# A change to a kernel

A Trainium2 kernel in Tile. Each change is traced through the code before it is run; then its result is given, and at the end why.

## The inputs

From the reference program:

~~~python
D_MODEL = 1024
BATCH = 1
SEQ = 512
DEPTH = 2
DEC_BATCH = 1
DEC_SEQ = 32
PAST_LEN = 512
CHUNK = 64
N_EVEN = (DEPTH + 1) // 2
N_ODD = DEPTH // 2
MIX_WIDTH = D_MODEL
SB_WIDTH = MIX_WIDTH // 2
SB_HEAD_DIM = 64
N_SB_HEADS = SB_WIDTH // SB_HEAD_DIM
SB_SCALE = SB_HEAD_DIM ** -0.5
Q_BLOCK = 128
D_RNN = MIX_WIDTH // 2
N_LRU_BLOCKS = 8
LRU_BLOCK = D_RNN // N_LRU_BLOCKS
CONV_W = 4
LRU_C = 8.0
IN_WIDTH = 3 * SB_WIDTH + 2 * D_RNN
POOL_WINDOWS = (2, 4, 8, 16)
N_POOL_GROUPS = len(POOL_WINDOWS)
POOL_GROUP = D_MODEL // N_POOL_GROUPS
POOL_BUF = max(POOL_WINDOWS) - 1
D_FF = -(-8 * D_MODEL // (3 * 256)) * 256
EPS = 1e-6
kernel_name = "stickbreak_rglru_pool_streaming_step"
_drawn_inputs = setup_inputs
def setup_inputs(seed: int = 0) -> dict:
    key = jax.random.key(seed)
    ks = jax.random.split(key, 32)
    def nrm(k, shape, scale=1.0):
        return jax.random.normal(k, shape, jnp.float32) * scale
    a0 = jax.random.uniform(ks[14], (N_EVEN, D_RNN), jnp.float32, minval=0.9, maxval=0.999) ** (1.0 / LRU_C)
    return {
        "x_prompt": nrm(ks[0], (BATCH, SEQ, D_MODEL)),
        "x_sample": nrm(ks[1], (DEC_BATCH, DEC_SEQ, D_MODEL)),
        "cache_sb_k": nrm(ks[2], (N_EVEN, DEC_BATCH, PAST_LEN, N_SB_HEADS, SB_HEAD_DIM)),
        "cache_sb_v": nrm(ks[3], (N_EVEN, DEC_BATCH, PAST_LEN, N_SB_HEADS, SB_HEAD_DIM)),
        "state_lru_h": nrm(ks[4], (N_EVEN, DEC_BATCH, D_RNN), 0.5),
        "state_lru_conv": nrm(ks[5], (N_EVEN, DEC_BATCH, CONV_W - 1, D_RNN)),
        "state_pool": nrm(ks[6], (N_ODD, DEC_BATCH, POOL_BUF, D_MODEL)),
        "hyb_w_in": nrm(ks[7], (N_EVEN, D_MODEL, IN_WIDTH), D_MODEL ** -0.5),
        "hyb_conv_w": nrm(ks[8], (N_EVEN, CONV_W, D_RNN), CONV_W ** -0.5),
        "hyb_conv_b": nrm(ks[9], (N_EVEN, D_RNN), 0.01),
        "hyb_rg_w": nrm(ks[10], (N_EVEN, N_LRU_BLOCKS, LRU_BLOCK, LRU_BLOCK), LRU_BLOCK ** -0.5),
        "hyb_rg_b": nrm(ks[11], (N_EVEN, D_RNN), 0.01),
        "hyb_ig_w": nrm(ks[12], (N_EVEN, N_LRU_BLOCKS, LRU_BLOCK, LRU_BLOCK), LRU_BLOCK ** -0.5),
        "hyb_ig_b": nrm(ks[13], (N_EVEN, D_RNN), 0.01),
        "hyb_lambda": jnp.log(a0) - jnp.log1p(-a0),
        "hyb_w_out": nrm(ks[15], (N_EVEN, MIX_WIDTH, D_MODEL), MIX_WIDTH ** -0.5),
        "pool_w": nrm(ks[16], (N_ODD, N_POOL_GROUPS, POOL_GROUP, POOL_GROUP), POOL_GROUP ** -0.5),
        "pool_scale": 1.0 + nrm(ks[17], (N_ODD, D_MODEL), 0.1),
        "norm_mix": 1.0 + nrm(ks[18], (DEPTH, D_MODEL), 0.1),
        "norm_ffn": 1.0 + nrm(ks[19], (DEPTH, D_MODEL), 0.1),
        "ffn_gate": nrm(ks[20], (DEPTH, D_MODEL, D_FF), D_MODEL ** -0.5),
        "ffn_up": nrm(ks[21], (DEPTH, D_MODEL, D_FF), D_MODEL ** -0.5),
        "ffn_down": nrm(ks[22], (DEPTH, D_FF, D_MODEL), D_FF ** -0.5),
        "norm_final": 1.0 + nrm(ks[23], (D_MODEL,), 0.1),
    }
def setup_inputs(seed=0):
    import zlib
    import numpy as np
    out = dict(_drawn_inputs(seed))
    spreads = {}
    factors = {'hyb_rg_b': 8.0, 'hyb_ig_b': 8.0}
    for name, (base, spread) in spreads.items():
        noise = np.random.default_rng([zlib.crc32(name.encode()), seed]).standard_normal(out[name].shape)
        drawn = base * np.exp(spread * noise) if base else spread * noise
        out[name] = __import__('jax').numpy.asarray(drawn.astype(out[name].dtype))
    for name, factor in factors.items():
        out[name] = (out[name] * factor).astype(out[name].dtype)
    return out
~~~

## The kernel

This version passes the check below. Parts that the changes do not touch are left out, as marked.

~~~python
import math
from contextlib import ExitStack
import concourse.bass as bass
import concourse.tile as tile
from concourse import mybir
from concourse.masks import make_identity
from concourse._compat import with_exitstack
F32 = mybir.dt.float32
F32R = mybir.dt.float32r
AF = mybir.ActivationFunctionType
ALU = mybir.AluOpType
P = 128
NS, NP = 32, 512
T = NS + NP
HN = T // 2
HALVES = ((0, slice(0, HN)), (1, slice(HN, T)))
LAST = (slice(0, NS + 256), slice(NS + 256, T))
D = 1024
KD = D // P
NH, DH = 8, 64
DR = 512
DFF = 2816
EPS = 1e-6
LT = 547
WINDOWS = (2, 4, 8, 16)
@with_exitstack
def kernel_body(
    ctx: ExitStack,
    tc: tile.TileContext,
    x_prompt, x_sample, cache_k, cache_v, st_h, st_conv, st_pool,
# ... lines 31 to 33 left out
):
    nc = tc.nc
    ve, ac, gp, pe = nc.vector, nc.scalar, nc.gpsimd, nc.tensor
    cst = ctx.enter_context(tc.tile_pool(name="cst", bufs=1))
    big = ctx.enter_context(tc.tile_pool(name="big", bufs=1))
    s2 = ctx.enter_context(tc.tile_pool(name="s2", bufs=2))
# ... lines 40 to 42 left out
    def opened(name, side, bufs=1):
# ... lines 44 to 47 left out
    hg, hp = opened("hp", "right")
    wg, wp = opened("wp", "right", 3)
    uid = [0]
    def nm(s):
        uid[0] += 1
        return f"{s}_{uid[0]}"
    def accp():
        return pacc.tile([P, 2, 512], F32, tag="acc", name=nm("acc"))
    def small(t="sm"):
        return psm.tile([P, 512], F32, tag=t, name=nm(t))
    turn = {"sA": 0, "sB": 0}
    def scr(t):
        i = turn[t] % 3 + 3 * (t == "sB")
        turn[t] += 1
        return sl.tile([P, 1024], F32, tag=f"w{i}", name=nm(t))
    rr = lambda ap: ap.bitcast(F32R)
    def half(ap):
        return ap.rearrange("p (a b) -> p a b", a=2)
    nosync = mybir.DependencyInfo(mybir.DependencyClass.NoSync, mybir.DependencyReason.DATA)
    phases = [[], []]
    def phase(table):
        ins = ac.preload_act_table_set(table).ins
        for p in phases[1]:
            tc.add_manual_dep(ins, p.name, nosync, reason="table")
        phases[0], phases[1] = [ins], []
    def act(*a, **k):
        i = ac.activation(*a, **k).ins
        for p in phases[0]:
            tc.add_manual_dep(i, p.name, nosync, reason="table")
# ... lines 77 to 88 stand in the diff
    make_identity(nc, ident)
    ones = cst.tile([P, P], F32, name="ones")
    gp.memset(ones, 1.0)
    eps = cst.tile([P, 1], F32, name="eps")
    gp.memset(eps, EPS)
    vec = cst.tile([96, P], F32, name="vec")
    flat = lambda a, r: a.rearrange(r, p=P)
    for r0, n, src in (
        (0, 16, flat(norm_mix, "l (k p) -> (l k) p")),
        (16, 16, flat(norm_ffn, "l (k p) -> (l k) p")),
        (32, 8, flat(norm_final, "(k p) -> k p")),
# ... lines 100 to 103 left out
        (72, 4, flat(ig_b[0], "(k p) -> k p")),
        (76, 4, flat(lam[0], "(k p) -> k p")),
        (80, 4, flat(st_h[0, 0], "(k p) -> k p")),
        (84, 12, flat(st_conv[0, 0], "i (k p) -> (i k) p")),
    ):
        gp.dma_start(vec[r0 : r0 + n], src)
    m01 = cst.tile([P, NS], F32, name="m01")
    gp.memset(m01, 1.0)
    for j in range(4):
        gp.affine_select(m01[32 * j : 32 * j + 32], m01[32 * j : 32 * j + 32], pattern=[[-1, NS]],
                         compare_op=ALU.is_gt, fill=0.0, base=0, channel_multiplier=1)
# ... lines 115 to 123 stand in the diff
        raw = wp.tile([P, 8, P], F32, tag="raw", name=nm("raw"))
        nc.sync.dma_start(raw[:, :nk], src.rearrange("(k p) m -> p k m", p=P))
        hi = wp.tile([P, 8, P], F32R, tag="whi", name=nm("whi"))
        ac.activation(hi[:, :nk], raw[:, :nk], AF.Copy)
        lo = wp.tile([P, 8, P], F32R, tag="wlo", name=nm("wlo"))
        ve.tensor_tensor(lo[:, :nk], raw[:, :nk], hi[:, :nk].bitcast(F32), op=ALU.subtract)
        return hi, lo
    def mm3(ps, w, wi, xh, xl, first, last, parts):
        wh, wl = w
        seq = [(wh, xh), (wh, xl), (wl, xh)]
        for j, (a, b) in enumerate(seq):
            for h, s in parts:
                pe.matmul(ps[:, h, : s.stop - s.start], lhsT=a[:, wi, :], rhs=b[:, s],
                          start=first and j == 0, stop=last and j == 2)
    def gemm_steps(ps, src, xh, xl, order=None, parts=HALVES):
# ... lines 139 to 141 left out
        def one(pos, j, i):
            if j == 0:
                w[0] = load_w(src[pos * P : (pos + step) * P, :], step)
            mm3(ps, w[0], i, xh[pos + i], xl[pos + i], pos + j == 0, pos + j == n - 1, parts)
        return [lambda a=(pos, j, i): one(*a)
                for pos in range(0, n, step) for j, i in enumerate(order or range(step))]
    def gemm(*a, **k):
        for f in gemm_steps(*a, **k):
            f()
    x = big.tile([P, KD, T], F32, name="x")
    def finish_rs(ss, parts):
        rt = s2.tile([P, 8], F32, tag="rt", name=nm("rt"), bufs=1)
        for r, c0, c1 in parts:
            act(rt[r, c0:c1], ss[r, c0:c1], AF.Sqrt, bias=eps[r], scale=1.0 / D)
            ve.reciprocal(rt[r, c0:c1], rt[r, c0:c1])
        return rt
    def spread(r, rt, ts):
        pb = small(), small()
        for t, s in enumerate(ts):
            n = s.stop - s.start
            o = pb[0][:, P * t : P * t + n] if t < 4 else pb[1][:, :n]
            pe.transpose(o, rt[:n, t : t + 1].to_broadcast([n, P]), ident[:n, :n])
        ac.activation(r[:, ts[0].start : ts[3].stop], pb[0], AF.Copy)
        ac.activation(r[:, ts[4]], pb[1][:, : ts[4].stop - ts[4].start], AF.Copy)
    class Norm:
        def __init__(self, gcol):
            self.gcol = gcol
            self.xh, self.xl = [], []
            self.acc = s2.tile([P, T + NS], F32, tag="nacc", name=nm("nacc"), bufs=1)[:, :T]
        def square(self, k):
            if k == 0:
                ac.activation(self.acc, x[:, k], AF.Square)
            else:
                t = s2.tile([P, T + NS], F32, tag="nsq", name=nm("nsq"), bufs=1)[:, :T]
                ac.activation(t, x[:, k], AF.Square)
                ve.tensor_add(self.acc, self.acc, t)
        def tiles(self, k):
            return [lp.tile([P, T], F32R, tag=f"x{p}{k}", name=nm("x" + p)) for p in "hl"]
        def split(self, k, f=None):
            g = col(self.gcol + k)
            h, l = self.tiles(k)
            (f or ac.activation)(h, x[:, k], AF.Copy, scale=g)
            ve.scalar_tensor_tensor(l, x[:, k], g, h.bitcast(F32), op0=ALU.mult, op1=ALU.subtract)
            self.xh.append(h)
            self.xl.append(l)
        def add(self, k):
            self.split(k)
            self.square(k)
        def rs_tok(self, parts):
            phase("sqrt_and_others")
            pr = small()
            sl = []
            for r0, c, a in parts:
                o = (slice(r0, r0 + a.shape[1]), c, c + 1)
                pe.matmul(pr[o[0], c : c + 1], lhsT=a, rhs=ones[:, 0:1], start=True, stop=True)
                sl.append(o)
            return finish_rs(pr, [(slice(0, P), 0, 4)] + sl[4:])
        def rs(self):
            r = self.r = s2.tile([P, T], F32, tag="rs", name=nm("rs"), bufs=1)
            ts = [slice(P * t, min(T, P * (t + 1))) for t in range(5)]
            rt = self.rs_tok([(0, t, self.acc[:, s]) for t, s in enumerate(ts)])
            return lambda: spread(r, rt, ts)
    class Norm2(Norm):
        def tiles(self, k):
            b = fb(k, "xs")
            return rr(b[:, :T]), rr(b[:, T:])
    class Forms(Norm):
# ... lines 209 to 212 left out
        def tmp(self, i):
            b = hp.tile([P, T], F32, tag=f"h{'hl'[i % 2]}{self.t0 + i // 2}", name=nm("tmp"))
            return b[:, :HN], b[:, HN:]
# ... lines 216 to 225 left out
        def put(self, n, j, src, scale=None):
            h, l = [t[:, j] for t in self.form(n)]
            if scale is None:
                ac.activation(h, src, AF.Copy)
                ve.tensor_tensor(l, src, h.bitcast(F32), op=ALU.subtract)
            else:
                ac.activation(h, src, AF.Copy, scale=scale)
                ve.scalar_tensor_tensor(l, src, scale, h.bitcast(F32), op0=ALU.mult, op1=ALU.subtract)
        def add(self, k):
            j, g = k % 4, col(self.gcol + k)
            x0, x1 = x[:, k, :HN], x[:, k, HN:]
            if k < 4:
# ... lines 238 to 241 left out
                ve.tensor_tensor(d, x0, x1, op=ALU.subtract)
                self.put("n1", j, d, g)
            else:
                d, g0 = self.d[j], col(self.gcol + j)
                (t, q), (r, _) = self.tmp(2 + 2 * (j % 3)), self.tmp(3 + 2 * (j % 3))
                ac.activation(t, x1, AF.Copy, scale=g)
                ve.scalar_tensor_tensor(q, d, g0, t, op0=ALU.mult, op1=ALU.add)
                self.put("n2", j, q, -1.0)
                self.put("b21", j, x0, g)
                ve.scalar_tensor_tensor(r, x[:, j, HN:], g0, t, op0=ALU.mult, op1=ALU.subtract)
                self.put("t3", j, r, -1.0)
                ve.scalar_tensor_tensor(q, x0, g, q, op0=ALU.mult, op1=ALU.subtract)
# ... lines 254 to 256 left out
    class LateForms(Forms):
        def block(self, k, h):
# ... lines 259 to 263 left out
            return [t[:, HN * (j % 2) : HN * (j % 2 + 1)] for t in self.f["b12", j - j % 2]]
        def tmp2(self, i):
            return [hp.tile([P, T], F32R if i > 3 else F32, tag=f"h{p}{i}", name=nm("tmp")) for p in "hl"]
        def add(self, k, at):
            gk, (j, i) = col(self.gcol + k), (k % 4, k % 4 // 2)
            bs = [(x[:, k, s], *self.block(k, h)) for h, s in HALVES]
            for src, h, _ in bs:
                ac.activation(h, src, AF.Copy, scale=gk)
            sq = self.acc if k == 0 else hp.tile([P, T], F32, tag=f"h{'hl'[k % 2]}0", name=nm("nsq"))
            ac.activation(sq, x[:, k], AF.Square)
            def low():
                for src, h, l in bs:
                    ve.scalar_tensor_tensor(l, src, gk, h.bitcast(F32), op0=ALU.mult, op1=ALU.subtract)
# ... lines 277 to 283 left out
            if k < 4:
                h, l = [b[:, j] for b in self.form("n1")]
                at(1, lambda: ve.tensor_tensor(d, x[:, k, :HN], x[:, k, HN:], op=ALU.subtract))
                at(2, lambda: ac.activation(h, d, AF.Copy, scale=gk))
                at(3, lambda: ve.scalar_tensor_tensor(l, d, gk, h.bitcast(F32), op0=ALU.mult, op1=ALU.subtract))
            else:
                at(1, lambda: ac.activation(t, x[:, k, HN:], AF.Copy, scale=gk))
        def sum(self, n, i, at):
            g = lambda k: col(self.gcol + k)
            d, t, q = [b[i] for b in (self.d, self.t, self.q)]
            o = d if n == "t3" else q
            h, l = [b[:, 2 * i : 2 * i + 2] for b in self.form(n)]
            def value():
                for j in range(2):
                    k = 2 * i + j
                    if n == "n2":
                        ve.scalar_tensor_tensor(q[:, j], d[:, j], g(k), t[:, j], op0=ALU.mult, op1=ALU.add)
                    elif n == "t3":
                        ve.scalar_tensor_tensor(d[:, j], x[:, k, HN:], g(k), t[:, j], op0=ALU.mult, op1=ALU.subtract)
                    else:
                        ve.scalar_tensor_tensor(q[:, j], x[:, 4 + k, :HN], g(4 + k), q[:, j], op0=ALU.mult, op1=ALU.subtract)
# ... lines 305 to 339 stand in the diff
        gp.memset(t, 0.0)
        wv = src[0].rearrange("(c two) i o -> two i c o", two=2)
        gp.dma_start(t[0:64, :, 0:64], wv[0])
        gp.dma_start(t[64:128, :, 64:128], wv[1])
    sp = cst.tile([P, 4], F32, name="sp")
    lq_ = cst.tile([P, 4], F32, name="lq_")
    ly = cst.tile([P, 4], F32, name="ly")
    ly2 = cst.tile([P, 4], F32, name="ly2")
    lam4 = cols[:, 76:80]
    phase("exp_and_others")
    ac.activation(lq_, lam4, AF.Abs)
    act(lq_, lq_, AF.Exp, scale=-1.0)
    ve.tensor_scalar(ly, lq_, 2.0, None, op0=ALU.add)
# ... lines 353 to 355 left out
    ve.tensor_scalar(lq_, ly2, 1.0 / 17, 1.0 / 15, op0=ALU.mult, op1=ALU.add)
    for n in (13, 11, 9, 7, 5, 3, 1):
        ve.tensor_mul(lq_, lq_, ly2)
        ve.tensor_scalar(lq_, lq_, 1.0 / n, None, op0=ALU.add)
    ve.tensor_mul(lq_, lq_, ly)
    ve.tensor_scalar(ly2, lam4, -1.0, 0.0, op0=ALU.mult, op1=ALU.max)
    ve.scalar_tensor_tensor(sp, lq_, 2.0, ly2, op0=ALU.mult, op1=ALU.add)
    spm4 = cst.tile([P, 4], F32, name="spm4")
    ve.tensor_scalar(spm4, sp, -4.0, None, op0=ALU.mult)
    sp2 = cst.tile([P, 4], F32, name="sp2")
    ve.tensor_scalar(sp2, sp, 2.0, None, op0=ALU.mult)
# ... lines 367 to 382 stand in the diff
            ve.scalar_tensor_tensor(Y[:, :LT], U[:, i : i + LT], col(48 + 4 * i + c), Y[:, :LT],
# ... lines 384 to 389 stand in the diff
            for s, e in ((0, 274), (274, LT)):
                pg = small("z" if s else "sm")
                pe.matmul(pg[:, : e - s], lhsT=bd[:, c, :], rhs=Y[:, s:e], start=True, stop=True)
                act(dst[:, s:e], pg[:, : e - s], AF.Tanh, bias=gb[:, gi + c : gi + c + 1], scale=0.5)
        ve.scalar_tensor_tensor(ti[:, :LT], ti[:, :LT], 1.0, Y[:, :LT], op0=ALU.add, op1=ALU.mult)
# ... lines 395 to 414 stand in the diff
            pe.transpose(pst[:8, P * c : P * (c + 1)], stt[:, c, :], ident)
        sto = s2.tile([P, 512], F32, tag="wt", name="sto")
        ve.tensor_copy(sto[:8], pst[:8])
        gp.dma_start(h_p[0], sto[0:1])
# ... lines 419 to 428 stand in the diff
    kcT = []
    def cached_k(p):
        pk = small()
        for t in range(4):
            o = 512 * (t % 2) + P * p
            pe.transpose(pk[:, P * t : P * (t + 1)], kraw[t // 2][:, o : o + P], ident)
# ... lines 435 to 442 stand in the diff
    def stick(w, f):
        n = w.shape[1]
        r = f[:, ::-1]
        ve.tensor_tensor_scan(r, r, r, 1.0, op0=ALU.mult, op1=ALU.min)
        ve.tensor_mul(w[:, : n - 1], w[:, : n - 1], f[:, 1:n])
    def unit_z(p, i):
        N = P * (i + 1)
        wt, ft = scr("sA"), scr("sB")
        for r in range(2):
            s = slice(64 * r, 64 * r + 64)
            zp = small("z")
            if i:
                (qh, ql), (kh, kl) = parts["q", p], parts["k", p]
                for j, (a, b) in enumerate(((qh, kh), (ql, kh), (qh, kl))):
# ... lines 457 to 460 left out
            act(f, zp[:, :N], AF.Sigmoid, scale=-1.0)
# ... lines 462 to 467 left out
    def unit_t(p, i, r):
        N = P * (i + 1)
        pw = small()
        for j in range(i + 1):
            pe.transpose(pw[:, P * j : P * (j + 1)], wts[p, i][:, r * N + P * j : r * N + P * (j + 1)], ident)
        wt = s2.tile([P, 512], F32, tag="wt", name=nm("wt"))
        ac.activation(wt[:, :N], pw[:, :N], AF.Copy)
        wts[p, i, r] = wt
    def unit_o(p, i):
        po = small()
# ... lines 478 to 481 left out
        d = slice(NS + P * i, NS + P * (i + 1))
        ac.activation(mh[p][:, d], po[:, :P], AF.Copy)
        ve.tensor_tensor(ml[p][:, d], po[:, :P], mh[p][:, d].bitcast(F32), op=ALU.subtract)
    wts = {}
    def k_tok(p):
        pk = small()
        for t in range(4):
            pe.transpose(pk[:, P * t : P * (t + 1)], kT[p][:, NS + P * t : NS + P * (t + 1)], ident)
        ko = big.tile([P, 512], F32, tag="ko", name=nm("ko"))
        ac.activation(ko, pk, AF.Copy)
        nc.sync.dma_start(k_p[0, 0].rearrange("(t p) h d -> p t (h d)", p=P)[:, :, P * p : P * (p + 1)],
                          ko.rearrange("p (t c) -> p t c", t=4))
    def k_smp(p):
        pk = small()
        pe.transpose(pk[:NS, :P], kT[p][:, 0:NS], ident)
        ks = big.tile([P, 512], F32, tag="ko", name=nm("ks"))
        ac.activation(ks[:NS, :P], pk[:NS, :P], AF.Copy)
        nc.sync.dma_start(k_s[0, 0].rearrange("t h d -> t (h d)")[:, P * p : P * (p + 1)], ks[:NS, :P])
    def v_tok(p):
        pk = small()
        for t in range(4):
            pe.transpose(pk[:, P * t : P * (t + 1)], vT[p][:, NS + P * t : NS + P * (t + 1)], ident)
        ac.activation(vtm[:, :, P * p : P * (p + 1)], pk.rearrange("p (t c) -> p t c", t=4), AF.Copy)
    def v_smp(p):
        pk = small()
        pe.transpose(pk[:NS, :P], vT[p][:, 0:NS], ident)
        ac.activation(vsm[:, P * p : P * (p + 1)], pk[:NS, :P], AF.Copy)
# ... lines 509 to 519 stand in the diff
        def q_out(ps):
            q = hp.tile([P, T], F32, tag=f"hh{8 + p}", name=nm("q"))
            ve.scalar_tensor_tensor(half(q[:, :T]), ps[:, :, :HN], DH ** -0.5, rsv, op0=ALU.mult, op1=ALU.mult)
            qT.append(q)
            split_in("q", p, q)
        def k_out(ps):
            k = hp.tile([P, T], F32, tag=f"hl{8 + p}", name=nm("k"))
            ve.tensor_mul(half(k[:, :T]), ps[:, :, :HN], rsv)
            kT.append(k)
# ... lines 529 to 535 stand in the diff
    def steps(src, xh, xl, out, **k):
        ps = []
        def first(f):
            ps.append(accp())
            fs.extend(gemm_steps(ps[0], src, xh, xl, **k))
        fs = []
        def go(j):
            if j == 0:
                first(None)
            fs[j]()
            if j == KD - 1:
                out(ps[0])
        return [lambda j=j: go(j) for j in range(KD)]
# ... lines 549 to 551 left out
    at = big.tile([P, P], F32, tag="at", name="at")
    def sample_z(r):
        s = slice(64 * r, 64 * r + 64)
        zp, zq = small("z"), small("z")
        for p in range(4):
            o = slice(32 * p, 32 * p + 32)
# ... lines 558 to 560 left out
        z, f = [scr(t)[:, :T] for t in ("sA", "sB")]
        for t, sg in ((f, -1.0), (z, 1.0)):
            act(t[:, 0:512], zp, AF.Sigmoid, scale=sg)
            act(t[:, 512:T], zq[:, :NS], AF.Sigmoid, scale=sg)
# ... lines 565 to 568 left out
    def sample_t(r, new):
        z = wts["s", r]
        pw = small()
        wt = s2.tile([P, 512], F32, tag="wt", name=nm("wt"))
        if new:
            pe.transpose(pw[:NS, :P], z[:, 512:T], ident)
            ac.activation(wt[:NS, :P], pw[:NS, :P], AF.Copy)
        else:
            for j in range(4):
                pe.transpose(pw[:, P * j : P * (j + 1)], z[:, P * j : P * (j + 1)], ident)
            ac.activation(wt, pw, AF.Copy)
        wts["s", r, new] = wt
    def sample_o(r):
        wt, wn = wts["s", r, 0], wts["s", r, 1]
        po = small()
# ... lines 584 to 588 left out
        for p in range(4):
            o = slice(32 * p, 32 * p + 32)
            ve.tensor_copy(at[o, 64 * r : 64 * r + 64], po[o, 64 * p : 64 * p + 64])
    def sample_out():
        pt = small()
        pe.transpose(pt[:, :P], at, ident)
        for p in range(4):
            ac.activation(mh[p][:, 0:NS], pt[:, NS * p : NS * (p + 1)], AF.Copy)
        for p in range(4):
            ve.tensor_tensor(ml[p][:, 0:NS], pt[:, NS * p : NS * (p + 1)], mh[p][:, 0:NS].bitcast(F32), op=ALU.subtract)
    def gate(c):
        def out(ps):
            g = hp.tile([P, T], F32, tag=f"hh{4 + c}", name=nm("G"))
            ve.tensor_mul(half(g), ps[:, :, :HN], rsv)
            t = s2.tile([P, T], F32, tag=("nacc", "nsq")[c % 2], name=nm("gt"), bufs=1)
            ac.activation(t, g, AF.Square, scale=0.044715 ** 0.5)
            ve.scalar_tensor_tensor(t, t, 1.0, g, op0=ALU.add, op1=ALU.mult)
            act(t, t, AF.Tanh, scale=(2.0 / math.pi) ** 0.5)
            ve.scalar_tensor_tensor(t, t, 1.0, g, op0=ALU.add, op1=ALU.mult)
            ve.scalar_tensor_tensor(t, t, 0.5, H[c], op0=ALU.mult, op1=ALU.mult)
            h = hp.tile([P, T], F32R, tag=f"hh{4 + c}", name=nm("mh"))
            l = hp.tile([P, T], F32R, tag=f"hl{4 + c}", name=nm("ml"))
            ac.activation(h, t, AF.Copy)
            ve.tensor_tensor(l, t, h.bitcast(F32), op=ALU.subtract)
            mh.append(h)
            ml.append(l)
        return steps(W0[:, 2048 + P * c : 2048 + P * (c + 1)], n0.xh, n0.xl, out)
    def add_x(ps, m):
        ve.tensor_add(half(x[:, m]), half(x[:, m]), ps[:, :, :HN])
    n1 = []
    def mix_out(m):
        def out(ps):
            add_x(ps, m)
# ... lines 622 to 633 stand in the diff
    free = 0
    for z, t, fs, a in sorted(us, key=lambda u: u[0]):
        t = max(z + 8, t, free)
        free = t + 3
        small_ones += [(z, fs[0], *a), (t, fs[1], *a, 0), (t + 1, fs[1], *a, 1), (free, fs[2], *a)]
# ... lines 639 to 645 stand in the diff
                g(*a)
    assert not small_ones
    v_out()
    lg.__exit__(None, None, None)
    lp2 = ctx.enter_context(tc.tile_pool(name="lp2", bufs=1, side="left", reuse_waits="tile"))
    def fb(i, n):
        return lp2.tile([P, 2176 if i == 12 else 1088], F32, tag=f"fb{i}", name=nm(n))
    spare, held = list(range(6)), {}
    def slot(n, dt=F32):
        i = spare.pop(0)
        t = (sl if i < 6 else sl2).tile([P, 1024], dt, tag=f"w{i}", name=nm(n))
        held[id(t)] = t, i
        return t
    def give(*ts):
        for t in ts:
            spare.append(held.pop(id(t))[1])
    v = lambda ap: ap.rearrange("p (u k m) -> p u k m", u=2, k=4)
    PAIRS = DFF // P // 2
    class Steps:
        def __init__(self):
            self.now, self.todo = 0, []
        def later(self, n, f):
            self.todo.append((self.now + n, f))
# ... lines 669 to 680 left out
    class Supply:
        def __init__(self, l, plain=False):
            self.l, self.raw, self.w, self.start = l, {}, {}, None
            self.ops = []
            for fp in range(PAIRS):
                self.base = 22 * fp - (6 if plain else 8) * bool(fp)
# ... lines 687 to 694 left out
        def rows(self, fp, at):
            fs, hs = self.due(fp)
            for (t0, t1), (f, h) in zip(at, [(f, h) for h in hs for f in fs[::2]]):
# ... lines 698 to 700 left out
                self.split(t1, (f // 2, h), (f // 2, h))
        def row(self, f, h):
            return [t.rearrange("p (i c) -> p i c", i=2)[:, f % 2] for t in self.need((f // 2, h))]
        def op(self, at, cost, f):
            self.ops.append((self.base + at, cost, f))
# ... lines 706 to 710 left out
        def split(self, at, n, *drop):
            def go():
                hi, lo, raw = slot(f"h{n[0]}", F32R), slot(f"l{n[0]}", F32R), self.raw[n]
                ac.activation(hi, raw, AF.Copy)
                ve.tensor_tensor(lo, raw, hi.bitcast(F32), op=ALU.subtract)
                self.w[n] = hi, lo
                give(*[self.raw.pop(d) for d in drop])
            self.op(at, 2, go)
        def blocks(self, at, n, *which):
            def go(t):
                for b, (f, kh) in enumerate(which):
                    for u, src in enumerate((ffn_gate, ffn_up)):
                        w = src[self.l][512 * kh : 512 * (kh + 1), P * f : P * (f + 1)].rearrange("(k p) m -> p k m", p=P)
                        if b:
                            gp.dma_start(v(t)[:, u], w, accum_op=ALU.add)
# ... lines 726 to 728 left out
        def add(self, at, n, a, b, *drop):
# ... lines 730 to 734 left out
        def pair(self, fp):
# ... lines 736 to 739 left out
            self.split(-11, n("a11"))
            self.split(-9, n("t1"))
            self.add(-8, n("t2"), n("t1"), n("a11"), n("t1"), n("a11"))
            self.blocks(-6, n("t3"), (f1, 0), (f0, 0))
            self.rows(fp, ((-4, 2), (-3, 3)))
            self.split(0, n("t2"))
            self.blocks(0, n("a12"), (f0, 1))
            self.blocks(2, n("a22"), (f1, 1))
            self.split(4, n("t3"), n("t3"))
            self.split(6, n("a12"))
            self.add(7, n("t4"), n("t2"), n("a12"), n("t2"), n("a12"))
            self.split(8, n("a22"), n("a22"))
            self.split(10, n("t4"), n("t4"))
        def plain(self, fp):
            for j, (t0, t1) in enumerate(((-20, -12), (-18, -10), (-9, -5), (-8, -4))):
                n = f"a{j // 2 + 1}{j % 2 + 1}", fp
                self.blocks(t0, n, (2 * fp + j // 2, j % 2))
                self.split(t1, n, n)
# ... lines 758 to 770 left out
    n1.append(Forms(16, 8))
    n1[0].add(0)
    n1[0].add(1)
    for m in range(2, KD):
# ... lines 775 to 778 left out
    hp = ctx.enter_context(tc.tile_pool(name="hp2", bufs=1, side="right", reuse_waits="tile"))
# ... lines 780 to 786 left out
    def hidden(n, t, f, hid):
        a, b = [hp.tile([P, T], F32R, tag=f"h{p}{f % 6}", name=nm("h" + p)) for p in "hl"]
        def low():
            ve.tensor_tensor(b, t, a.bitcast(F32), op=ALU.subtract)
            hid[f] = a, b
        beat.later(n, lambda: ac.activation(a, t, AF.Copy))
        beat.later(n + 1, low)
    def plain(sup, nin, hid):
        s, out = [sc.tile([P, 2 * T], F32, tag=t, bufs=1, name=nm(t)).rearrange("p (f c) -> p f c", f=2) for t in "su"]
        acc = {}
        def mm(i, us, k, bank=None):
            for u in us:
                n = f"a{i + 1}{k // 4 + 1}", 0
                wh, wl = [v(w)[:, u, k % 4] for w in sup.need(n)]
                for h in range(2):
                    if k == 0:
                        acc[i, u, h] = bank()[:, :HN]
                    bh, bl = nin.block(k, h)
                    for j, (a, b) in enumerate(((wh, bh), (wh, bl), (wl, bh))):
                        pe.matmul(acc[i, u, h], lhsT=a, rhs=b, start=k == 0 and j == 0, stop=k == KD - 1 and j == 2,
# ... lines 807 to 809 left out
        def gate_out(i):
            for h, c in HALVES:
# ... lines 812 to 814 left out
        def up_out(i):
            for h, c in HALVES:
# ... lines 817 to 819 left out
    def strassen(sup, nin, fp, hid):
        st = {}
        def product(i, u):
            if i == 0 and u == 0:
                st["s"], st["u"] = [sc.tile([P, 2 * T], F32, tag=t, bufs=1, name=nm(t)).rearrange("p (f c) -> p f c", f=2) for t in "su"]
            if i == 0:
                st["abc", u] = [sc.tile([P, HN], F32, tag=t, name=nm(t)) for t in "abc"]
            bank = "XZXXYXZ"[i]
            first = i in (0, 1, 4)
            if first:
                st[bank, u] = (small("z") if bank == "Z" else one("xy"))[:, :HN]
            o = st[bank, u]
            a, b = ORDER[i]
            (wh, wl), (bh, bl) = [v(w) for w in sup.need((a, fp))], nin.form(b)
            beat.tick(sup)
            mms = [m for k in range(4) for m in ((wh[:, u, k], bh[:, k]), (wh[:, u, k], bl[:, k]))]
            mms += [(wl[:, u, k], bh[:, k]) for k in range(4)]
            for n, (lt, r) in enumerate(mms):
# ... lines 838 to 840 left out
            pa, pb, pc = st["abc", u]
            s, out = st["s"], st["u" if u else "s"]
            h0, h1 = slice(0, HN), slice(HN, T)
            def gate(j):
                ve.tensor_mul(s[:, j, h1], s[:, j, h1], nin.r[:, h1])
                beat.later(1, lambda: act(s[:, j], s[:, j], AF.Silu))
                beat.later(2 if j else 1, lambda: ve.tensor_mul(s[:, j], s[:, j], nin.r))
            if i == 0:
                ac.activation(pa, o, AF.Copy)
            elif i == 2:
                ac.activation(pb, o, AF.Copy)
            elif i == 3:
                ac.activation(pc, o, AF.Copy)
                Z = st["Z", u]
                beat.later(1, lambda: ve.scalar_tensor_tensor(out[:, 1, h1], Z, -1.0, pc, op0=ALU.mult, op1=ALU.subtract))
            elif i == 4:
                ve.tensor_tensor(out[:, 0, h0], o, pa, op=ALU.add)
                if not u:
                    beat.later(1, lambda: ve.tensor_mul(s[:, 0, h0], s[:, 0, h0], nin.r[:, h0]))
            elif i == 5 and u == 0:
                ve.scalar_tensor_tensor(s[:, 1, h0], o, -1.0, nin.r[:, h0], op0=ALU.mult, op1=ALU.mult)
                gate(1)
            elif i == 5:
                def up():
                    ve.scalar_tensor_tensor(out[:, 1, h0], o, -1.0, s[:, 1, h0], op0=ALU.mult, op1=ALU.mult)
# ... lines 866 to 868 left out
            elif i == 6 and u == 0:
                ve.tensor_tensor(s[:, 0, h1], o, pb, op=ALU.add)
                gate(0)
            elif i == 6:
                ve.tensor_tensor(out[:, 0, h1], o, pb, op=ALU.add)
# ... lines 874 to 876 left out
    def ffn(sup, nin, after=None, mid={}, last=None, first=None):
        hid = {} if first is None else first
        def down(fp):
            fs, hs = sup.due(fp)
            def bank(m, hf, s):
# ... lines 882 to 884 left out
                c = slice(P * (m % 4), P * (m % 4 + 1))
                ps = small()[:, :HN]
                for i, f in enumerate(fs):
                    (wh, wl), (a, b) = sup.row(f, m // 4), hid[f]
                    for j, (lt, r) in enumerate(((wh, a), (wh, b), (wl, a))):
                        pe.matmul(ps, lhsT=lt[:, c], rhs=r[:, s], start=i == 0 and j == 0,
                                  stop=i == len(fs) - 1 and j == 2)
                xs = x[:, m, s]
                ve.tensor_add(xs, xs, ps)
# ... lines 894 to 896 left out
            return [lambda a=(m, hf, s): bank(*a) for h in hs for m in range(4 * h, 4 * h + 4) for hf, s in HALVES] if fs else []
        def last_down():
            fs, _ = sup.due(PAIRS)
            groups = [(0, 1)] + [(m,) for m in range(2, KD)]
            for ms in groups:
                ps = {(m, h): one("ps")[:, :HN] for m in ms for h in range(2)}
                for i, f in enumerate(fs):
                    for (m, h), o in ps.items():
# ... lines 905 to 939 left out
    TS = [(NS, P)] + [(NS + P - 15 + BW * t, P) for t in range(3)] + [(T - NL - 15, NL + 15), (0, NS)]
# ... lines 941 to 984 left out
    hist = big.tile([P, P], F32, tag="at", name="hist")[:, :120].rearrange("p (k t) -> p k t", k=KD)
# ... lines 986 to 1021 left out
    with tc.manual_schedule(engines=queues):
# ... lines 1023 to 1086 left out
    with tc.manual_schedule(engines=queues):
# ... lines 1088 to 1102 left out
        rt = n2.rs_tok([(0, j, a2[:, c : c + n]) for j, (c, n) in enumerate(TS)] + [(0, 6, na30)])
# ... lines 1104 to 1149 left out
    def final(sup, hid):
# ... lines 1151 to 1165 left out
        def add(t, fs, stop):
# ... lines 1167 to 1200 left out
    with tc.manual_schedule(engines=queues):
# ... lines 1202 to 1214 left out
def kernel(**inputs):
# ... lines 1216 to 1222 left out
    for name in _INS:
        a = _np.ascontiguousarray(inputs[name])
        arrays[f"in_{name}_dram"] = a
        args.append(nc.dram_tensor(f"in_{name}_dram", a.shape, _mybir.dt.from_np(a.dtype), kind="ExternalInput").ap())
    for i, (shape, dtype) in enumerate(_OUTS):
        dt = _mybir.dt.from_np(_np.dtype(dtype))
        args.append(nc.dram_tensor(f"out_{i}_dram", shape, dt, kind="ExternalOutput").ap())
# ... lines 1230 to 1233 left out
~~~

## The check

Each version is built for the chip and then run in the instruction-level simulator with its race detector on. The run must end, and the outputs must be finite and agree with the reference within bounds. A version can fail by a data race, a semaphore race, a deadlock, NaN or inf, wrong values, a read of memory that it has not written, or a refusal by the build. The simulator fills memory that was never written with NaN and refuses most reads of bytes that still belong to an earlier tile. Tile gives a tile its slot at its first write; tiles of one tag take their slots in the order in which the code first writes them, while other ready work may be reordered; a deadlock over slots is found when the kernel is built.

## Change 1, to the kernel above

~~~diff
--- before.py
+++ after.py
@@ -77,12 +77,13 @@
         phases[1].append(i)
     W0 = w_in[0]
     xin = []
-    for t in range(4):
-        xt = scr(("sA", "sA", "sA", "sB", "sB")[t])
-        nc.sync.dma_start(xt, x_prompt[0, P * t : P * (t + 1), :])
-        xin.append(xt)
     xsin = scr("sB")
     nc.sync.dma_start(xsin[:NS], x_sample[0])
+    def load_x(t):
+        xin.append(scr("sB" if t == 3 else "sA"))
+        nc.sync.dma_start(xin[t], x_prompt[0, P * t : P * (t + 1), :])
+    load_x(0)
+    load_x(1)
     gvec = cst.tile([KD, P], F32, name="gvec")
     ac.dma_start(gvec, norm_mix[0].rearrange("(k p) -> k p", p=P))
     ident = cst.tile([P, P], F32, name="ident")
@@ -115,9 +116,6 @@
     mone = cst.tile([P, NS], F32, name="mone")
     gp.tensor_scalar(mone, m01, -1.0, 1.0, op0=ALU.mult, op1=ALU.add)
     cols0 = cst.tile([P, KD], F32, name="cols0")
-    pc = small()
-    pe.transpose(pc[:, :KD], gvec, ident[:KD, :KD])
-    ve.tensor_copy(cols0, pc[:, :KD])
     cols = cst.tile([P, 96], F32, name="cols")
     col = lambda i: cols[:, i : i + 1] if i >= KD else cols0[:, i : i + 1]
     def load_w(src, nk):
@@ -305,35 +303,74 @@
             at(0, value)
             at(1, lambda: ac.activation(h, o, AF.Copy, scale=-1.0))
             at(2, lambda: ve.scalar_tensor_tensor(l, o, -1.0, h.bitcast(F32), op0=ALU.mult, op1=ALU.subtract))
-    warm = accp()
-    for i in range(6):
-        pe.matmul(warm[:, 0, :P], lhsT=ones, rhs=ones, start=True, stop=True)
     n0 = Norm(0)
-    for t in range(4):
+    for k in range(KD):
+        h, l = n0.tiles(k)
+        n0.xh.append(h)
+        n0.xl.append(l)
+    def turned(t, tags):
         for h in range(2):
-            px = small(("sm", "z")[h])
+            px = small(tags[h])
             for k in range(4):
                 pe.transpose(px[:, P * k : P * (k + 1)], xin[t][:, P * (4 * h + k) : P * (4 * h + k + 1)], ident)
             ve.tensor_copy(x[:, 4 * h : 4 * h + 4, NS + P * t : NS + P * (t + 1)], px.rearrange("p (k s) -> p k s", k=4))
-    pxs = small()
-    for k in range(KD):
-        pe.transpose(pxs[:, NS * k : NS * (k + 1)], xsin[:NS, P * k : P * (k + 1)], ident[:NS, :NS])
-    ve.tensor_copy(x[:, :, 0:NS], pxs[:, : NS * KD].rearrange("p (k s) -> p k s", k=KD))
-    for k in range(KD):
-        n0.split(k, act)
-    pc = small()
-    pe.transpose(pc[:, :96], vec, ident[:96, :96])
-    ve.tensor_copy(cols, pc[:, :96])
+    def split0(s):
+        for k in range(KD):
+            h, l = n0.xh[k][:, s], n0.xl[k][:, s]
+            act(h, x[:, k, s], AF.Copy, scale=col(k))
+            ve.scalar_tensor_tensor(l, x[:, k, s], col(k), h.bitcast(F32), op0=ALU.mult, op1=ALU.subtract)
     junk = scr("sB")
     ss = cst.tile([P, 8], F32, name="ss")
-    for t in range(4):
-        ac.activation(junk, xin[t], AF.Square, accum_out=ss[:, t : t + 1])
-    ac.activation(junk[:NS], xsin[:NS], AF.Square, accum_out=ss[:NS, 4:5])
-    phase("sqrt_and_others")
-    rt = finish_rs(ss, [(slice(0, P), 0, 4), (slice(0, NS), 4, 5)])
     rs = s2.tile([P, T], F32, tag="rs", name="rs0", bufs=1)
-    spread(rs, rt, [slice(NS + P * t, NS + P * (t + 1)) for t in range(4)] + [slice(0, NS)])
     rsv = half(rs)
+    U0 = W0[:, 1536 : 1536 + DR]
+    pe_order = tc.manual_schedule(engines={mybir.EngineType.PE})
+    with pe_order:
+        pu = [accp(), accp()]
+        for i in range(6):
+            pe.matmul(pu[0][:, 0, :P], lhsT=ones, rhs=ones, start=True, stop=True)
+        pc = small()
+        pe.transpose(pc[:, :KD], gvec, ident[:KD, :KD])
+        ve.tensor_copy(cols0, pc[:, :KD])
+        pxs = small()
+        for k in range(KD):
+            pe.transpose(pxs[:, NS * k : NS * (k + 1)], xsin[:NS, P * k : P * (k + 1)], ident[:NS, :NS])
+        ve.tensor_copy(x[:, :, 0:NS], pxs[:, : NS * KD].rearrange("p (k s) -> p k s", k=KD))
+        turned(0, ("sm", "z"))
+        turned(1, ("sm", "z"))
+        wu = [load_w(U0[:, :P], 8)]
+        split0(HALVES[0][1])
+        zs = small("z"), small("z")
+        ub = [[p[:, h] for h in range(2)] for p in pu] + [zs]
+        def half_u(c, h, ks=range(KD)):
+            (wh, wl), s = wu[c], HALVES[h][1]
+            for k in ks:
+                for j, (a, b) in enumerate(((wh, n0.xh), (wh, n0.xl), (wl, n0.xh))):
+                    pe.matmul(ub[c][h][:, :HN], lhsT=a[:, k, :], rhs=b[k][:, s],
+                              start=k == 0 and j == 0, stop=k == KD - 1 and j == 2)
+        load_x(2)
+        half_u(0, 0)
+        turned(2, ("sm", "sm"))
+        wu.append(load_w(U0[:, P : 2 * P], 8))
+        load_x(3)
+        half_u(1, 0)
+        turned(3, ("sm", "sm"))
+        wu.append(load_w(U0[:, 2 * P : 3 * P], 8))
+        half_u(2, 0)
+        for t in range(4):
+            ac.activation(junk, xin[t], AF.Square, accum_out=ss[:, t : t + 1])
+        ac.activation(junk[:NS], xsin[:NS], AF.Square, accum_out=ss[:NS, 4:5])
+        split0(HALVES[1][1])
+        half_u(0, 1)
+        half_u(1, 1)
+        pc = small()
+        pe.transpose(pc[:, :96], vec, ident[:96, :96])
+        ve.tensor_copy(cols, pc[:, :96])
+        phase("sqrt_and_others")
+        rt = finish_rs(ss, [(slice(0, P), 0, 4), (slice(0, NS), 4, 5)])
+        half_u(2, 1, range(4))
+        spread(rs, rt, [slice(NS + P * t, NS + P * (t + 1)) for t in range(4)] + [slice(0, NS)])
+        half_u(2, 1, range(4, KD))
     kcs = [lp.tile([P, 512], F32, tag=f"kc{i}", name=nm("kc")) for i in range(2)]
     bdr, bdi = [t.rearrange("p (c o) -> p c o", c=4) for t in kcs]
     for t, src in ((bdr, rg_w), (bdi, ig_w)):
@@ -367,16 +404,14 @@
     gb = cst.tile([P, 8], F32, name="gb")
     ve.tensor_scalar(gb, cols[:, 68:76], 0.5, None, op0=ALU.mult)
     stt = cst.tile([P, 4, 8], F32, name="stt")
-    H, lru = [], []
-    for c in range(4):
-        ps = accp()
-        gemm(ps, W0[:, 1536 + P * c : 1536 + P * (c + 1)], n0.xh, n0.xl)
+    H, lru, convd = [], {}, {}
+    def lru_conv(c, ps):
         U = scr("sA")
         ve.tensor_copy(U[:, 0:3], cols[:, 84 + c : 96 : 4])
         gp.memset(U[:, 35:38], 0.0)
-        ve.tensor_mul(U[:, 3:35], ps[:, 0, 0:NS], rs[:, 0:NS])
-        ve.tensor_mul(U[:, 38 : 38 + HN - NS], ps[:, 0, NS:HN], rs[:, NS:HN])
-        ve.tensor_mul(U[:, 38 + HN - NS : 550], ps[:, 1, :HN], rs[:, HN:])
+        ve.tensor_mul(U[:, 3:35], ps[0][:, 0:NS], rs[:, 0:NS])
+        ve.tensor_mul(U[:, 38 : 38 + HN - NS], ps[0][:, NS:HN], rs[:, NS:HN])
+        ve.tensor_mul(U[:, 38 + HN - NS : 550], ps[1][:, :HN], rs[:, HN:])
         Y = scr("sB")
         ve.tensor_scalar(Y[:, :LT], U[:, 0:LT], col(48 + c), col(64 + c), op0=ALU.mult, op1=ALU.add)
         for i in range(1, 4):
@@ -384,6 +419,9 @@
                                     op0=ALU.mult, op1=ALU.add)
         gp.tensor_copy(stt[:, c, 2:5], U[:, 547:550])
         gp.tensor_copy(stt[:, c, 5:8], U[:, 32:35])
+        convd[c] = Y
+    def lru_gates(c):
+        Y = convd[c]
         tr = hp.tile([P, 548], F32, tag=f"hh{4 + c}", name=nm("tr"))
         ti = hp.tile([P, 548], F32, tag=f"hl{c}", name=nm("ti"))
         for bd, dst, gi in ((bdr, tr, 0), (bdi, ti, 4)):
@@ -395,20 +433,30 @@
         a = hp.tile([P, 548], F32, tag=f"hh{c}", name=nm("a"))
         act(a[:, :LT], tr[:, :LT], AF.Exp, bias=spm4[:, c : c + 1], scale=spm4[:, c : c + 1])
         act(tr[:, :LT], tr[:, :LT], AF.Tanh, bias=sp2[:, c : c + 1], scale=sp2[:, c : c + 1])
-        lru.append((a, tr, ti))
-    phase("sqrt_and_others")
-    for c in range(4):
+        lru[c] = (a, tr, ti)
+    def lru_roots():
+        phase("sqrt_and_others")
+        for c in range(4):
+            a, tr, ti = lru[c]
+            act(tr[:, :LT], tr[:, :LT], AF.Sqrt, scale=0.25)
+        phase("sigmoid_and_others")
+    for c in range(3):
+        lru_conv(c, ub[c])
+    mark = []
+    def behind(i):
+        tc.add_manual_dep(i.ins, mark[-1].ins.name, nosync, reason="order")
+    def lru_in(c):
         a, tr, ti = lru[c]
-        act(tr[:, :LT], tr[:, :LT], AF.Sqrt, scale=0.25)
-        ve.scalar_tensor_tensor(tr[:, :LT], a[:, :LT], 1.0, tr[:, :LT], op0=ALU.add, op1=ALU.mult)
+        behind(ve.scalar_tensor_tensor(tr[:, :LT], a[:, :LT], 1.0, tr[:, :LT], op0=ALU.add, op1=ALU.mult))
         gp.tensor_mul(ti[:, :LT], ti[:, :LT], tr[:, :LT])
+    def lru_scan(c):
+        a, tr, ti = lru[c]
         h = hp.tile([P, T], F32, tag=f"hl{4 + c}", name=nm("H"))
-        ve.tensor_tensor_scan(h[:, 0:NS], a[:, 0:NS], ti[:, 0:NS], col(80 + c), op0=ALU.mult, op1=ALU.add)
+        behind(ve.tensor_tensor_scan(h[:, 0:NS], a[:, 0:NS], ti[:, 0:NS], col(80 + c), op0=ALU.mult, op1=ALU.add))
         ve.tensor_tensor_scan(h[:, NS:], a[:, 35:LT], ti[:, 35:LT], 0.0, op0=ALU.mult, op1=ALU.add)
         gp.tensor_copy(stt[:, c, 0:1], h[:, T - 1 : T])
         gp.tensor_copy(stt[:, c, 1:2], h[:, NS - 1 : NS])
         H.append(h)
-    phase("sigmoid_and_others")
     def states_out():
         pst = small()
         for c in range(4):
@@ -419,10 +467,12 @@
         gp.dma_start(h_s[0], sto[1:2])
         gp.dma_start(c_p[0, 0], sto[2:5])
         gp.dma_start(c_s[0, 0], sto[5:8])
-    kraw = [scr("sA"), scr("sB")]
-    for t in range(4):
-        nc.sync.dma_start(kraw[t // 2][:, 512 * (t % 2) : 512 * (t % 2 + 1)],
-                          cache_k[0, 0, P * t : P * (t + 1)].rearrange("t h d -> t (h d)"))
+    kraw = []
+    def load_k():
+        kraw.extend((scr("sA"), scr("sB")))
+        for t in range(4):
+            nc.sync.dma_start(kraw[t // 2][:, 512 * (t % 2) : 512 * (t % 2 + 1)],
+                              cache_k[0, 0, P * t : P * (t + 1)].rearrange("t h d -> t (h d)"))
     vc = [lp.tile([P, 512], F32, tag=f"vc{t}", name=nm("vc")) for t in range(4)]
     for t in range(4):
         nc.sync.dma_start(vc[t], cache_v[0, 0, P * t : P * (t + 1)].rearrange("t h d -> t (h d)"))
@@ -435,8 +485,10 @@
         kc = lp.tile([P, 512], F32, tag=f"kc{p}", name=nm("kc"))
         ac.activation(kc, pk, AF.Copy)
         kcT.append(kc)
-    mh = [hp.tile([P, T], F32R, tag=f"hh{p}", name=nm("mh")) for p in range(4)]
-    ml = [hp.tile([P, T], F32R, tag=f"hl{p}", name=nm("ml")) for p in range(4)]
+    mh, ml = [], []
+    def mixed(p):
+        mh.append(hp.tile([P, T], F32R, tag=f"hh{p}", name=nm("mh")))
+        ml.append(hp.tile([P, T], F32R, tag=f"hl{p}", name=nm("ml")))
     vtm = lp.tile([P, 2048], F32, tag="vtm", name="vtm").rearrange("p (t c) -> p t c", t=4)
     vsm = lp.tile([NS, 512], F32, tag="vsm", name="vsm")
     qT, kT = [], []
@@ -509,11 +561,11 @@
     vT = []
     parts = {}
     def split_in(name, p, t):
-        i = 4 if name == "q" else 6
+        i = (4 if name == "q" else 6) if p else (10 if name == "q" else 11)
         h = hp.tile([P, 512], F32R, tag=f"hh{i}", name=nm(name + "h"))
-        l = hp.tile([P, 512], F32R, tag=f"hh{i + 1}", name=nm(name + "l"))
+        l = hp.tile([P, 512], F32R, tag=f"hh{i + 1}" if p else f"hl{i}", name=nm(name + "l"))
         ac.activation(h, t[:, NS:T], AF.Copy)
-        ve.tensor_tensor(l, t[:, NS:T], h.bitcast(F32), op=ALU.subtract)
+        mark.append(ve.tensor_tensor(l, t[:, NS:T], h.bitcast(F32), op=ALU.subtract))
         parts[name, p] = h, l
     def qkv(p):
         pq, pk, pv = accp, accp, accp
@@ -529,7 +581,7 @@
             split_in("k", p, k)
         def v_out(ps):
             v = s2.tile([P, T], F32, tag=("nacc", "nsq")[p % 2], name=nm("v"), bufs=1)
-            ve.tensor_mul(half(v[:, :T]), ps[:, :, :HN], rsv)
+            mark.append(ve.tensor_mul(half(v[:, :T]), ps[:, :, :HN], rsv))
             vT.append(v)
         return [f for j, out in enumerate((q_out, k_out, v_out))
                 for f in steps(W0[:, 512 * j + P * p : 512 * j + P * (p + 1)], n0.xh, n0.xl, out)]
@@ -622,12 +674,17 @@
             if m > 1:
                 n1[0].add(m)
         return steps(w_out[0][:, P * m : P * (m + 1)], mh, ml, out, order=(4, 5, 6, 0, 1, 2, 7, 3))
-    main = [f for p in range(4) for f in qkv(p)] + [f for c in range(4) for f in gate(c)]
+    GATES_AT = (1, 7, 12, 17)
+    main = steps(U0[:, 3 * P :], n0.xh, n0.xl, lambda ps: lru_conv(3, [ps[:, h] for h in range(2)]))
+    main += [f for p in range(4) for f in qkv(p)] + [f for c in range(4) for f in gate(c)]
     main += [f for pair in zip(mix_out(0), mix_out(1)) for f in pair]
-    small_ones = [(4 + 2 * p, cached_k, p) for p in range(4)] + [(20, states_out)]
+    small_ones = [(GATES_AT[c], lru_gates, c) for c in range(4)] + [(GATES_AT[3] + 1, lru_roots), (GATES_AT[3], load_k)]
+    small_ones += [(GATES_AT[3] + 8 + 2 * p, cached_k, p) for p in range(4)] + [(45, states_out)]
+    small_ones += [(19 + 6 * c, lru_in, c) for c in range(4)] + [(23 + 6 * c + bool(c), lru_scan, c) for c in range(4)]
+    small_ones += [(24 * p + 24, mixed, p) for p in range(4)]
     us = []
     for p in range(4):
-        at_k, at_v = 24 * p + 15 + 3, 24 * p + 23 + 3
+        at_k, at_v = 24 * p + (18 if p else 22), 24 * p + 23 + 3
         small_ones += [(at_k, k_tok, p), (at_k + 2, k_smp, p), (at_v, v_tok, p), (at_v + 3, v_smp, p)]
         us += [(at_k + 1 + 5 * i, at_v + 2, (unit_z, unit_t, unit_o), (p, i)) for i in range(4)]
     us += [(110 + 6 * r, 0, (sample_z, sample_t, sample_o), (r,)) for r in range(2)]
@@ -639,7 +696,7 @@
     small_ones += [(free + 4, sample_out)]
     small_ones.sort(key=lambda e: e[0])
     with tc.manual_schedule(engines={mybir.EngineType.PE}):
-        for n, f in enumerate(main):
+        for n, f in enumerate(main, -KD):
             f()
             while small_ones and small_ones[0][0] <= n:
                 _, g, *a = small_ones.pop(0)
~~~

### Trace

1. The hunks, in order.
 - Loads: `xsin` takes `scr("sB")` first, and `load_x` is split into two early and two late calls.
 - `cols0`: its transpose moves down.
 - Start: `n0` tiles are made up front. `turned`, `split0` and `half_u` run under a PE manual order, with `pu` (two `acc` tiles) and `zs` (two `z` tiles) holding three gemms.
 - LRU: split into `lru_conv`, `lru_gates`, `lru_roots`, `lru_in` and `lru_scan`. `lru` becomes a dict, and NoSync edges go through `mark`.
 - `kraw` moves into `load_k`; `mh`/`ml` grow through `mixed`.
 - `split_in` uses tags hh10/hl10/hh11/hl11 for p=0.
 - `main` gains eight steps and counts from -8; the timetable changes.

2. Scratch slots. sA hands out w0–w2 and sB hands out w3–w5.
 - Calls: xsin w3, xin0 w0, xin1 w1, junk w4 (called before `load_x(2)`), xin2 w2, xin3 w5.
 - Totals are three sA and three sB, so U0..U3 get w0, w1, w2, w0 and Y0..Y3 get w3, w4, w5, w3. `kraw` then gets w1 and w4.
 - `xin[t]` is indexed after the append of the same t, calls 0..3 in order, so the index matches.

3. Do the operands of the first half exist in time? `HALVES[0]` is columns 0..271.
 - `pxs` writes 0..31, `turned(0)` 32..159, `turned(1)` 160..287, all before `split0(HALVES[0][1])`.
 - `turned(2)` and `turned(3)` write 288..543 before `split0(HALVES[1][1])`, which reads 272..543.
 - `cols0` is copied before the first `col(k)` with k<8, and `cols` before `lam4` and `col(48+c)`. Every byte has its writer earlier in the code.

4. PSUM groups. `pu[c][:, h]` is 512 fp32, one 2 KiB bank per half.
 - The Trainium skill's PSUM page says a `first_mm` clears bits over the whole bank containing the output. Could a second group open in the same bank?
 - `half_u(0,0)` is in bank h=0 and `half_u(0,1)` in h=1; `half_u(2,1)` is split at k=4 around `spread`, whose transposes go to two `sm` tiles.
 - The warm matmuls use `pu[0][:, 0, :P]` before `half_u(0,0)` starts with `start=k == 0 and j == 0`. No open group shares a bank.

5. Do the PE order and the PSUM slots lock? Before `zs` is first written, `turned(0)` and `turned(1)` have used `z` and their copies release it. `turned(2)` and `turned(3)` use only `sm`.
 - The next `acc` tile, for conv 3, needs `pu[0]` released by the U0 products, which need `rs`, hence `spread`, earlier in PE order.
 - q of p=0 needs `pu[1]`, released by `lru_conv(1)`. The gates' first `z` needs `zs` released by `lru_conv(2)`.
 - Buffer counts are on left-out lines; two live `acc`, `sm` and `z` tiles also occur in `mix_out` pairs, `spread` and `sample_z`.
 - Weights: three live sets in the `wp` pool of three. The fourth waits for `half_u(0,1)`, already issued.

6. Y3 takes w3 while Y0 still has readers. `lru_conv(3)` is emitted at n=-1 and `lru_gates(0)` at n=1, so Y3's first write waits for code written later. Is that a cycle?
 - `lru_gates(0)` needs Y0, `bdr`, `bdi`, `gb`, hh4, hl0, and PE steps n=0 and 1.
 - Those q steps need `n0` and the `pu[1]` bank, not Y3. The k step at n=8 needs conv 3's bank, released by U3's products; U3 is in w0, free after Y0's taps and the two `stt` copies.
 - Vector and ScalarE are not in the manual order, so Y0's reads may go ahead of Y3. No edge returns.

7. Later scratch. `load_k` at 17 takes w1 (U1) and w4 (Y1, read at 7).
 - `unit_z(0,i)` runs at 23, 28, 33, 38 with pairs w2/w5, w0/w3, w1/w4, w2/w5. w5 holds Y2, read at 12; w3 holds Y3, read at 17.
 - The pair w1/w4 at 33 follows the last `cached_k` at 25+6=31.
 - At 38, w2 is free after `unit_t` at 31 and 32; at 43, w0 after 36 and 37. The order holds for the middle trip too: 48 against 41 and 42.
 - `kc0`/`kc1` are reused at 25 and 27, after the last gates at 17.

8. hp tags. tr sits in hh4..hh7, last read by `lru_in` at 19, 25, 31, 37.
 - `split_in("q",1)` at n=31 takes hh4, hh5; `split_in("k",1)` at 39 takes hh6, hh7. Both follow the readers in code.
 - For p=0 the parts sit in hh10, hl10, hh11, hl11, read until 38; q of p=2 takes hh10 at 55 and k of p=2 takes hl10 at 63. Sizes are [P,512] inside tags already holding [P,T].

9. Do the `behind` edges close a cycle? `lru_in(0)` at 19 follows the k split of p=0 (n=15).
 - `lru_in(2)` at 31 follows the q split of p=1, whose hh5 needs `lru_in(1)`, written at 25. `lru_in(3)` at 37 has the same mark.
 - `lru_scan(3)` at 42 follows the k split of p=1, whose hh7 needs `lru_in(3)`. Every edge points back, and both ends are Vector instructions.

10. Tables. `lru_gates` runs at 1, 7, 12, 17 under the exp set; the Trainium skill's ScalarE page lists tanh there. `lru_roots` at 18 issues the Sqrts and then `phase("sigmoid_and_others")`; the first Sigmoid is at 23. `act` ties each call to its load.

11. The mixed lists. `mix_out(0)` is built while `mh` is empty. Does it fix a length early? `steps` calls `gemm_steps` only in `first`, at j==0, near n=128.
 - `mixed` appends at 24, 48, 72, 96 and `gate(0)` at 103, so positions 0..3 come before 4..7.
 - `unit_o(0,0)` writes `mh[0]` at 34, after the append at 24 and `lru_scan(0)` at 23 releasing a0. For p=3 the append at 96 precedes the first `unit_t` at 99 or later.
 - `states_out` at 45 falls between `unit_o` at 44 and `unit_t` at 46, so the two `wt` slots rotate, and `stt` is complete after 42.

12. Forecast. No step gave a fault. The riskiest new access is Y3's write into w3 ahead in code of Y0's gates; it closes because `lru_gates(0)` depends on nothing from Y3 and only PE is ordered by hand. Values keep the same products and formulae. What remains uncertain is the builder's handling of that slot inversion and the left-out pool sizes. The version is expected to pass.

Verdict before the run: it passes the check (chance of passing: 83 in 100).

### Result

The version passed the check.

## Why change 1 passed

A near version deadlocked:

~~~text
DeadlockException: Deadlock detected!
Tile whi_248_1601 (needed by I-1602, InstActivation from kernel.py::125) is waiting for a slot of tag 'whi' of pool 'wp' (bufs=3); all of that tag's slots are held by whi_178_1187, whi_202_1332, whi_228_1485.
Tile kl_174_1174 (needed by I-1176, InstTensorTensor from kernel.py::568) is waiting for a slot of tag 'hh7' of pool 'hp' (bufs=1); all of that tag's slots are held by tr_108_796.
Tile raw_310_1978 (needed by I-1979, InstDMACopy from kernel.py::123) is waiting for a slot of tag 'raw' of pool 'wp' (bufs=3); all of that tag's slots are held by raw_247_1599, raw_266_1725, raw_290_1862.
[cut]
~~~

From that version to this one:

~~~diff
--- before.py
+++ after.py
@@ -681,5 +681,5 @@
     small_ones = [(GATES_AT[c], lru_gates, c) for c in range(4)] + [(GATES_AT[3] + 1, lru_roots), (GATES_AT[3], load_k)]
     small_ones += [(GATES_AT[3] + 8 + 2 * p, cached_k, p) for p in range(4)] + [(45, states_out)]
-    small_ones += [(20 + 8 * c, lru_in, c) for c in range(4)] + [(28 + 8 * c, lru_scan, c) for c in range(4)]
+    small_ones += [(19 + 6 * c, lru_in, c) for c in range(4)] + [(23 + 6 * c + bool(c), lru_scan, c) for c in range(4)]
     small_ones += [(24 * p + 24, mixed, p) for p in range(4)]
     us = []
~~~

The change could most easily have broken at the last `lru_in`. In `split_in`, the low k part of p=1 takes `hh7`, a tag with one slot, which `tr` of c=3 holds until `lru_in(3)` has read it. `lru_in` also calls `behind`, an edge after `mark[-1]`.

With `(19 + 6 * c, lru_in, c)`, `lru_in(3)` comes at 37. The newest mark is then the q split of p=1 (n=31), whose `hh4` and `hh5` are freed by `lru_in` at 19 and 25. The k split comes at 39, so every edge points back.

In the near version, `20 + 8 * c` puts `lru_in(3)` at 44, after the k split's mark at 39. `behind` makes it wait for the very subtract that needs `hh7`, and that subtract waits for `tr`. The message names this pair: `kl_174_1174` (needed by I-1176) waits for `hh7`, held by `tr_108_796`. The `whi` and `raw` waits are likely consequences.

The rule comes from the code and the message: an edge in `behind` must not start at the instruction that waits for the slot its own instruction frees. The build found the deadlock, so no program reached a chip.

The trace in hindsight. The forecast was right. Step 9 decided it. It ties `lru_in(3)` at 37 to the q split of p=1, and notes that the k split's `hh7` needs `lru_in(3)`. Recounted, the k split ends at n=39 and `lru_scan(3)` is at 42, so the order holds. Step 8 pairs `hh7` with its reader correctly.

Step 12 is false in "only PE is ordered by hand": `behind` adds edges between Vector instructions, and `act` adds table edges on ScalarE. The conclusion survives, because `lru_gates(0)` carries no `behind` edge and `act` ties its calls only to the table load written before them.

Step 5 rests on left-out buffer counts for the PSUM pools; step 6 rests on how the builder treats Y3 taking w3 before Y0's gates in code. The pass settles both doubts for the build and the simulator.

To carry over. When a timetable change moves an instruction that carries an edge after the newest mark, find which marked instruction it then follows, and check that this one does not need a single-slot tag which the moved instruction must free.
